# A change to a kernel

A Trainium2 kernel in raw Bass. Each change is traced through the code before it is run; then its result is given, and at the end why.

## The inputs

From the reference program:

~~~python
D_MODEL = 1024
BATCH = 1
SEQ = 2048
DEPTH = 1
D_LRU = D_MODEL // 2
D_CM = D_MODEL - D_LRU
D_MIX = D_LRU + D_CM
LRU_HEADS = 8
LRU_HEAD_DIM = D_LRU // LRU_HEADS
CM_GROUPS = 8
CONV_SHORT = 4
CONV_LONG = 31
LRU_C = 8.0
D_FF = ((8 * D_MODEL + 3 * 256 - 1) // (3 * 256)) * 256
D_IN = 2 * D_LRU + 2 * D_CM
EPS = 1e-6
kernel_name = "hymba_style_rglru_conformer_hybrid"
_drawn_inputs = setup_inputs
def setup_inputs(seed: int = 0) -> dict:
    key = jax.random.key(seed)
    ks = jax.random.split(key, 24)
    f32 = jnp.float32
    def nrm(k, shape, fan_in, scale=1.0):
        return jax.random.normal(k, shape, f32) * (scale * fan_in ** -0.5)
    def gain(k, shape):
        return 1.0 + 0.05 * jax.random.normal(k, shape, f32)
    def bias(k, shape):
        return 0.02 * jax.random.normal(k, shape, f32)
    u = jax.random.uniform(ks[9], (DEPTH, D_LRU), f32, 0.9, 0.999)
    a0 = u ** (1.0 / LRU_C)
    lru_lambda = jnp.log(a0) - jnp.log1p(-a0)
    return {
        "x": jax.random.normal(ks[0], (BATCH, SEQ, D_MODEL), f32),
        "norm_mix": gain(ks[1], (DEPTH, D_MODEL)),
        "w_in": nrm(ks[2], (DEPTH, D_MODEL, D_IN), D_MODEL),
        "conv4_w": nrm(ks[3], (DEPTH, CONV_SHORT, D_LRU), CONV_SHORT),
        "conv4_b": bias(ks[4], (DEPTH, D_LRU)),
        "gate_a_w": nrm(ks[5], (DEPTH, LRU_HEADS, LRU_HEAD_DIM, LRU_HEAD_DIM), LRU_HEAD_DIM),
        "gate_a_b": bias(ks[6], (DEPTH, D_LRU)),
        "gate_x_w": nrm(ks[7], (DEPTH, LRU_HEADS, LRU_HEAD_DIM, LRU_HEAD_DIM), LRU_HEAD_DIM),
        "gate_x_b": bias(ks[8], (DEPTH, D_LRU)),
        "lru_lambda": lru_lambda,
        "dw31_w": nrm(ks[10], (DEPTH, CONV_LONG, D_CM), CONV_LONG),
        "dw31_b": bias(ks[11], (DEPTH, D_CM)),
        "cm_ln_g": gain(ks[12], (DEPTH, D_CM)),
        "cm_ln_b": bias(ks[13], (DEPTH, D_CM)),
        "out_norm_lru": gain(ks[14], (DEPTH, D_LRU)),
        "out_norm_cm": gain(ks[15], (DEPTH, D_CM)),
        "w_out": nrm(ks[16], (DEPTH, D_MIX, D_MODEL), D_MIX, 0.5),
        "norm_ffn": gain(ks[17], (DEPTH, D_MODEL)),
        "w_gate": nrm(ks[18], (DEPTH, D_MODEL, D_FF), D_MODEL),
        "w_up": nrm(ks[19], (DEPTH, D_MODEL, D_FF), D_MODEL),
        "w_down": nrm(ks[20], (DEPTH, D_FF, D_MODEL), D_FF, 0.5),
        "norm_final": gain(ks[21], (D_MODEL,)),
    }
def setup_inputs(seed=0):
    import zlib
    import numpy as np
    out = dict(_drawn_inputs(seed))
    spreads = {}
    factors = {'gate_a_b': 8.0,
     'gate_x_b': 8.0,
     'dw31_b': 4.316,
     'cm_ln_g': 2.988,
     'cm_ln_b': 8.0,
     'out_norm_lru': 4.092,
     'out_norm_cm': 3.473,
     'norm_ffn': 3.088}
    for name, (base, spread) in spreads.items():
        noise = np.random.default_rng([zlib.crc32(name.encode()), seed]).standard_normal(out[name].shape)
        drawn = base * np.exp(spread * noise) if base else spread * noise
        out[name] = __import__('jax').numpy.asarray(drawn.astype(out[name].dtype))
    for name, factor in factors.items():
        out[name] = (out[name] * factor).astype(out[name].dtype)
    return out
~~~

## The kernel

This version passes the check below. Parts that the changes do not touch are left out, as marked.

~~~python
from contextlib import ExitStack
import concourse.bass as bass
from concourse import mybir
ALU = mybir.AluOpType
ACT = mybir.ActivationFunctionType
F32 = mybir.dt.float32
F32R = mybir.dt.float32r
BF16 = mybir.dt.bfloat16
P = 128
TILE = 512
KIB = 1024
EPS = 1e-6
LRU_C = 8.0
SCRATCH = 1024
def hybrid_block(nc, x, norm_mix, w_in, conv4_w, conv4_b, gate_a_w, gate_a_b, gate_x_w, gate_x_b,
                 lru_lambda, dw31_w, dw31_b, cm_ln_g, cm_ln_b, out_norm_lru, out_norm_cm,
                 w_out, norm_ffn, w_gate, w_up, w_down, norm_final, out):
    S, D = x.shape[1], x.shape[2]
# ... lines 19 to 24 left out
    HALF = 2 * TILE
    NH = S // HALF
# ... lines 27 to 29 left out
    UNITS = NH * NJ
    PPAIRS = 2 * UNITS
    FI = F // P // 2
# ... lines 33 to 35 left out
    assert D == 2 * CH == 1024 and F % (2 * P) == 0 and S == NH * HALF and NH == 2
# ... lines 37 to 50 left out
    h2_scr = nc.dram_tensor("h2_scr", [NH, P, KD, HALF], F32).ap()
    hs_scr = nc.dram_tensor("hs_scr", [4, P, KD // 2, TILE], F32).ap()
    f_scr = nc.dram_tensor("f_scr", [8, FI, P, NH, TILE], F32).ap()
    x2_scr = nc.dram_tensor("x2_scr", [NT, P, D], F32).ap()
    with ExitStack() as ctx:
# ... lines 56 to 58 left out
        def sem(name):
            return ctx.enter_context(nc.semaphore(name))
# ... lines 61 to 73 left out
        gt = at("gt", [P, 2, HALF], F32, 56 * KIB)
# ... lines 75 to 78 left out
        fs = at("fs", [P, 5, TILE], F32, 204 * KIB)
# ... lines 80 to 143 left out
        WD = {1: ((0, 0), (1, 1), ALU.add), 2: ((0, 0),), 3: ((0, 1), (1, 1), ALU.subtract),
              4: ((1, 0), (0, 0), ALU.subtract), 5: ((1, 1),), 6: ((0, 0), (0, 1), ALU.add), 7: ((1, 0), (1, 1), ALU.add)}
        PLUS, MINUS = ALU.add, ALU.subtract
# ... lines 147 to 170 left out
        acc = ctx.enter_context(nc.psum_tensor("acc", [P, HALF], F32))
# ... lines 172 to 183 left out
        s_act = sem("act_step")
        s_gws = sem("gate_weights_split")
        s_x = [sem(f"x_loaded{s}") for s in range(3)]
        s_std = sem("std_ready")
        s_xn = sem("x_normed")
        s_hhi = sem("h_hi_ready")
        s_hlo = sem("h_lo_ready")
        s_aux_done = [sem(f"aux_done{b}") for b in range(2)]
        s_rr = sem("r_ready")
        s_w = [sem(f"w_loaded{s}") for s in range(2)]
        s_whi = sem("w_hi_ready")
        s_wlo = sem("w_lo_ready")
        s_pair = [sem(f"pair_done{b}") for b in range(4)]
        s_free = [sem(f"pair_free{b}") for b in range(4)]
        s_tap0 = sem("tap0_done")
        s_prod = sem("short_products_ready")
        s_cadd = sem("short_taps_added")
        s_two = sem("two_minus_p_ready")
        s_conv4 = sem("conv4_done")
        s_chi = sem("c_hi_ready")
        s_clo = sem("c_lo_ready")
        s_glu = sem("glu_done")
        s_conv31 = sem("conv31_done")
        s_te = sem("tanh_and_exp_ready")
        s_p = sem("one_minus_a_ready")
        s_q = sem("a2_minus_one_ready")
        s_root = sem("root_ready")
        s_a = sem("a_ready")
        s_ir = sem("i_ready")
        s_ic = sem("ic_done")
        s_sic = sem("sqrt_times_ic")
        s_h = sem("scan_done")
        s_hl = sem("last_state_kept")
        s_fin = sem("unit_final")
        s_dst = [sem(f"d_stored{s}") for s in range(2)]
        s_yst = [sem(f"y_stored{s}") for s in range(2)]
        s_nld = [sem(f"norm_loaded{m}") for m in range(S // TILE)]
        s_fold = sem("chunks_summed")
        s_mean = sem("mean_done")
        s_dc = sem("centred")
        s_sq = sem("squares_ready")
        s_var = sem("var_done")
        s_nstd = sem("ln_std")
        s_dn = sem("ln_scaled")
        s_ysw = sem("swish_done")
        s_sq2 = sem("squares2_ready")
        s_sqy = sem("squares_lru_ready")
        s_rm1 = sem("rms_cm_done")
        s_rm2 = sem("rms_lru_done")
        s_rsty = sem("rms_lru_read")
        s_rsts = sem("rms_cm_read")
        s_rms = sem("rms_ready")
        s_yswst = [sem(f"swish_stored{m}") for m in range(S // TILE)]
        s_yl = [sem(f"y_loaded{s}") for s in range(2)]
        s_yhi = sem("y_hi_ready")
        s_ylo = sem("y_lo_ready")
        s_out = [sem(f"out_bank_done{b}") for b in range(4)]
        s_outf = [sem(f"out_bank_read{b}") for b in range(4)]
        s_xr = [sem(f"residual_loaded{n}") for n in range(4)]
        s_tr = [sem(f"turned{b}") for b in range(2)]
        s_std2 = sem("std2_ready")
        s_hn = sem("hn_ready")
        s_h2c = sem("h2_copied")
        s_h2st = [sem(f"h2_stored{n}") for n in range(2)]
        s_x2st = [sem(f"x2_stored{n}") for n in range(2)]
        s_a0 = sem("first_half_loaded")
        s_sum0 = sem("first_half_sums")
        s_ald = [sem(f"a_loaded{n}") for n in range(7)]
        s_ahi = sem("a_hi_ready")
        s_alo_pool = sem("a_lo_by_pool")
        s_alo_dve = sem("a_lo_by_dve")
        s_mraw = [sem(f"matrix_loaded{b}") for b in range(2)]
        s_t = sem("weight_sums")
        s_mhi = sem("matrix_hi_ready")
        s_mlo = sem("matrix_lo_ready")
        s_pr = [sem(f"product_done{n}") for n in range(7)]
        s_copy = sem("psum_copied")
        s_c = sem("quarter_summed")
        s_silu = sem("silu_done")
# ... lines 263 to 270 stand in the diff
        s_dld = [sem(f"down_operands_loaded{n}") for n in range(2)]
        s_dhi = sem("down_hi_ready")
        s_dlo = sem("down_lo_ready")
        s_down = sem("down_done")
        s_downf = sem("down_read")
        s_x2ld = [sem(f"x2_loaded{r}") for r in range(2)]
        s_fsq = sem("final_row_ready")
        s_ost = sem("out_stored")
        MH = 2 * FI
        MATS = NH * MH
        QUADS = (1, 2, 3, 4)
        N0 = NJ + 1
        SCAN_AT, CENTRE_AT, LATE_AT = 22, 16, 27
        W_OUT_AT = (12, 14, 17, 19)
        CENTRE_AT_LAST, ROW0_AT = 16, 24
        X_NORM_AT = (7, 8, 9, 10, 12, 13, 14, 15)
        X_LO_AT = (9, 10, 11, 12, 14, 15, 16, 17)
        SCAN_AT_LAST = 11
        NORM_STEP = {2: 2, 3: 5}
        TURN_FIRST = {(1, 0, 0): 0, (1, 0, 4): 1, (1, 1, 0): 2, (1, 1, 4): 3}
        TURN_REST = {(0, 0, 1): 4, (0, 0, 5): 5, (0, 1, 1): 6, (0, 1, 5): 7}
        GATES_REST = (0, 0, 5)
        NORM_BETWEEN = (0, 1, 2)
        LOAD_AT, SUM_AT = 10, (12, 13)
        A_LO_POOL = {(0, 0): 1, (0, 1): 2, (0, 6): 3}
        A_LO_DVE = {(0, 2): 1, (0, 3): 2, (0, 4): 3, (0, 5): 4}
        A_LO_DVE.update({(1, n): 5 + n for n in range(7)})
        def copied(m, what):
            return 3 * m + {"y": 1, "p5": 2, "u2": 3}[what]
        def summed_quarter(m, what):
            return 3 * m + {"11": 1, "12": 2, "22": 3}[what]
        def aux_x(g):
            return g if g < TPH else g + NS * (NJ - 1)
        def aux_g(u, st):
            return (TPH if u < NJ - 1 else NT) + NS * u + st
        FOLDS = [(0, "mean"), (0, "lru"), (0, "var"), (1, "var"), (1, "cm")]
        FOLDS += [(2, "mean"), (2, "var"), (2, "lru"), (3, "mean"), (2, "cm"), (3, "var"), (3, "lru"), (3, "cm")]
        def folded(m, what):
            return 2 * (FOLDS.index((m, what)) + 1)
        def yb(w):
            return w % 2 + 2 * (w // TPH)
        AUX_USES = NT + NS * UNITS
        def w_out_gain(k):
            return col(k % NJ, R_ONL if k < NJ else R_ONC)
        block = ctx.enter_context(nc.Block())
        @block.sync
        def _(sp_):
            def load_pair_from(q, a, b):
                sp_.dma_start(w_raw[q % 2][:, 0], a).then_inc(s_w[q % 2], 16)
                sp_.dma_start(w_raw[q % 2][:, 1], b).then_inc(s_w[q % 2], 16)
            def load_pair(q):
                u, which = divmod(q, 2)
                j = u % NJ
                if q >= 2:
                    sp_.wait_ge(s_wlo, q - 1)
                c0 = 2 * CH * (1 - which) + j * P
                load_pair_from(q, w_in_r[:, :, c0:c0 + P], w_in_r[:, :, c0 + CH:c0 + CH + P])
            def load_x(g):
                if g >= 3:
                    sp_.wait_ge(s_aux_done[1], aux_x(g - 3) + 1)
                sp_.dma_start(xt[g % 3][:, :], xr[g]).then_inc(s_x[g % 3], 16)
            def store_d(u):
                h, j = divmod(u, NJ)
                sp_.wait_ge(s_conv31, u + 1)
                sp_.dma_start(d_scr[j, :, h * HALF:(h + 1) * HALF], dst[u % 2][:, :]).then_inc(s_dst[u % 2], 16)
            def store_y(u):
                h, j = divmod(u, NJ)
                sp_.wait_ge(s_fin, u + 1)
                sp_.dma_start(y_scr[j, :, h * HALF:(h + 1) * HALF], gel[u % 2][:, :]).then_inc(s_yst[u % 2], 16)
            load_x(0)
            sp_.dma_start(g_row[:, :], norm_mix.broadcast_to([P, D])).then_inc(s_gmix, 16)
            load_x(1)
            load_x(2)
            load_pair(0)
            rows = [(dw31_w[0], R_DW, TAPS31), (dw31_b, R_DWB, 1), (conv4_w[0], R_C4, TAPS4), (conv4_b, R_C4B, 1),
                    (gate_a_b, R_BA, 1), (gate_x_b, R_BX, 1), (lru_lambda, R_LAM, 1), (cm_ln_g, R_LNG, 1),
                    (cm_ln_b, R_LNB, 1), (out_norm_lru, R_ONL, 1), (out_norm_cm, R_ONC, 1)]
            for src, r, n in rows:
                sp_.dma_start(par_rows[r:r + n, 0:CH], src).then_inc(s_par, 16)
# ... lines 350 to 400 left out
            def load_matrix(m, i=None):
# ... lines 402 to 404 left out
                if i is None:
# ... lines 406 to 491 left out
            def store_operand(m, h, i, at_step):
                step = FI * h + at_step
                source, done = {3: (gt[:, 0, 0:TILE], (s_fm, 3 * step + 1)), 4: (gt[:, 1, TILE:HALF], (s_fm, 3 * step + 3)),
                                1: (fs[:, 0], (s_fsp, 3 * step + 1)), 5: (fs[:, 1], (s_fsp, 3 * step + 2)),
                                7: (fs[:, 2], (s_fsp, 3 * step + 3)), 6: (fs[:, 3], (s_fsd, 2 * step + 1)),
                                2: (fs[:, 4], (s_fsd, 2 * step + 2))}[m]
                sp_.wait_ge(*done)
                sp_.dma_start(f_scr[m, i, :, h].rearrange("a p s -> (a p) s") if not isinstance(i, int)
                              else f_scr[m, i, :, h], source).then_inc(s_fst[m - 1], 16)
# ... lines 501 to 509 left out
            for h in range(NH):
# ... lines 511 to 530 left out
                if h + 1 < NH:
                    next_matrices(h, FI - 1, FI - 1)
                    sp_.wait_ge(s_qst, 64 * len(QUADS))
                    for n in range(7):
                        sp_.wait_ge(s_pr[n], MH)
                        source = {0: quarter(1, "A12"), 1: quarter(1, "A11"), 6: quarter(1, "A22")}.get(n)
                        sp_.dma_start(a_raw[n][:, :, :], hs_scr[n - 2] if source is None else source
# ... lines 538 to 541 left out
            def load_step(j):
                p, k = STEPS[j]
                m, (c0, c1) = DOWN_ORDER[p], CHUNKS[k]
                if p == 0 or k == 0:
                    sp_.wait_ge(s_fst[m - 1], 16 * (NH * FI - (j < 2)))
                if j >= 2:
                    sp_.wait_ge(s_dlo, 2 * (j - 1))
                sp_.dma_start(f_raw[j % 2][:, 0:c1 - c0].rearrange("p c (h s) -> p c h s", h=NH),
# ... lines 550 to 565 left out
            sp_.wait_ge(s_f21, NH * FI)
# ... lines 567 to 580 left out
        def _(pool):
# ... lines 582 to 593 left out
            def split_lo(q):
                pool.wait_ge(s_whi, q + 1)
                g.tensor_tensor(w_lo[q % 2][:, :, :, :], w_raw[q % 2][:, :, :, :], f32(w_hi[q % 2][:, :, :, :]),
                                ALU.subtract).then_inc(s_wlo, 1)
# ... lines 598 to 627 left out
            def short_sums(u):
# ... lines 629 to 631 left out
                g.tensor_tensor(c[:, :], c[:, :], prod[0][:, :], ALU.add).then_inc(s_cadd, 1)
                pool.wait_ge(s_cadd, 2 * u + 1)
                pool.wait_ge(s_prod, 3 * u + 2)
                g.tensor_tensor(c[:, :], c[:, :], prod[1][:, :], ALU.add).then_inc(s_cadd, 1)
                pool.wait_ge(s_cadd, 2 * u + 2)
                pool.wait_ge(s_prod, 3 * u + 3)
                g.tensor_tensor(c[:, :], c[:, :], prod[0][:, :], ALU.add).then_inc(s_conv4, 1)
# ... lines 639 to 642 left out
            def fold(m, what):
                into = ny[m] if what == "lru" else nsq[m]
                source = nd[m] if what == "mean" else into
                pool.wait_ge(*{"mean": (s_nld[m], 32), "lru": (s_sqy, m + 1), "var": (s_sq, m + 1),
                               "cm": (s_sq2, m + 1)}[what])
                g.tensor_tensor(into[:, 0:2], source[:, 0:2], source[:, 2:4], ALU.add).then_inc(s_fold, 1)
                pool.wait_ge(s_fold, folded(m, what) - 1)
                g.tensor_tensor(into[:, 0], into[:, 0], into[:, 1], ALU.add).then_inc(s_fold, 1)
            gated(0)
            for u in range(UNITS):
                if u == N0:
                    fold(0, "mean")
                if u == N0 + 1:
                    fold(0, "lru")
                    fold(0, "var")
                if 2 * u + 2 < PPAIRS:
                    split_lo(2 * u + 2)
                if u >= 1:
                    gated_input(u - 1)
                    decay(u - 1)
                    decay_square(u - 1)
                short_sums(u)
                if u >= 1:
                    scan_input(u - 1)
                pool.wait_ge(s_chi, u + 1)
                g.tensor_tensor(c_lo[:, :], cv[u % 2][:, :], f32(c_hi[:, :]), ALU.subtract).then_inc(s_clo, 1)
                if 2 * u + 3 < PPAIRS:
                    split_lo(2 * u + 3)
                if u + 1 < UNITS:
                    gated(u + 1)
                if u >= 1:
                    output(u - 1)
            def y_lo_part(w):
                pool.wait_ge(s_yhi, w + 1)
                g.tensor_tensor(y_lo[yb(w)][:, :, :], y_raw[yb(w)][:, :, :], f32(y_hi[yb(w)][:, :, :]),
                                ALU.subtract).then_inc(s_ylo, 1)
            def raw_lo(m, b):
                pool.wait_ge(s_mhi, 2 * m + 1)
                g.tensor_tensor(b_lo[b][:, :, :, :], m_raw[b][:, 0:3], f32(b_hi[b][:, :, :, :]), ALU.subtract
                                ).then_inc(s_mlo, 1)
            def sums_lo(m, b):
                pool.wait_ge(s_mhi, 2 * m + 2)
                g.tensor_tensor(t_lo[b][:, :, :, :], t_sum[b][:, :, :, :], f32(t_hi[b][:, :, :, :]), ALU.subtract
                                ).then_inc(s_mlo, 1)
            def a_low(n):
                pool.wait_ge(s_ahi, n + 1)
                g.tensor_tensor(a_lo[n][:, :, :], a_raw[n][:, :, :], f32(a_hi[n][:, :, :]), ALU.subtract
                                ).then_inc(s_alo_pool, 1)
            gated_input(UNITS - 1)
            pool.wait_ge(s_yst[0], 16 * UNITS // 2)
            y_lo_part(0)
            decay(UNITS - 1)
            decay_square(UNITS - 1)
            y_lo_part(1)
            scan_input(UNITS - 1)
            fold(1, "var")
            y_lo_part(2)
            output(UNITS - 1)
            fold(1, "cm")
            for w in range(3, NT):
                if w == NT - 1:
                    raw_lo(0, 0)
                    pool.wait_ge(s_sum0, 4)
                    a_low(0)
                y_lo_part(w)
                for m, first in NORM_STEP.items():
                    if w == {2: 3, 3: 5}[m]:
                        fold(m, "mean")
                    if w - first == 2:
                        fold(m, "var")
                        fold(m, "lru")
                    if w - first == 4:
                        fold(m, "cm")
            def hidden(m, i, n):
                c, st, source, what = ((0, 0, y2s, "11"), (1, 0, u2s, "12"), (1, 1, p5s, "22"))[n]
                tile = gt[:, c, st * TILE:(st + 1) * TILE]
                pool.wait_ge(s_c, summed_quarter(m, what))
                pool.wait_ge(s_silu, 4 * i + n + 1)
                g.tensor_tensor(tile, tile, source[:, :], ALU.mult).then_inc(s_fm, 1)
            def quad_sums(k):
                pool.wait_ge(s_qld, 64 * (k + 1))
                for n, (into, x1, op, x2_, waits) in enumerate(((3, 2, ALU.add, 3, 0), (2, 0, ALU.subtract, 2, 1),
                                                                (0, 3, ALU.subtract, 0, 2), (1, 1, ALU.subtract, 0, 3))):
# ... lines 726 to 742 stand in the diff
                    raw_lo(m + 1, 0)
                else:
                    f_low(0)
                hidden(m, i, 0)
                if not last:
                    sums_lo(m + 1, 0)
                else:
# ... lines 750 to 757 stand in the diff
                pool.wait_ge(s_dhi, 2 * j + 1)
                g.tensor_tensor(f_lo[j % 3][:, 0:n], f_raw[j % 2][:, 0:n], f32(f_hi[j % 3][:, 0:n]), ALU.subtract
                                ).then_inc(s_dlo, 1)
            def wd_low(j):
                c = step_chunks(j)
                n = c[1] - c[0]
                pool.wait_ge(s_dhi, 2 * j + 2)
                g.tensor_tensor(wd_lo[j % 3][:, 0:n], wd_raw[j % 2][:, 0, 0:n], f32(wd_hi[j % 3][:, 0:n]), ALU.subtract
                                ).then_inc(s_dlo, 1)
            a_low(1)
            sums_lo(0, 0)
            for h in range(NH):
                first = MH * h
                for i in range(QUADS[-1] + 1 if h == 0 else 0):
                    gate_block(first + 2 * i, FI * h + i if i else None, i == 1)
                    if h == 0 and i == 0:
                        a_low(6)
                    up_block(first + 2 * i + 1, FI * h + i, first=h == 0 and i == 0)
                    if i in QUADS:
                        quad_sums(QUADS.index(i))
                with pool.Fori(QUADS[-1] + 1 if h == 0 else 0, FI - 1) as i:
                    gate_block(2 * i + first, i + FI * h)
                    up_block(2 * i + first + 1, i + FI * h)
                gate_block(first + MH - 2, FI * (h + 1) - 1)
# ... lines 782 to 788 stand in the diff
        @block.scalar
        def _(act):
            a = nc.scalar
            steps = [0]
            def step(ins):
                steps[0] += 1
                ins.then_inc(s_act, 1)
                act.wait_ge(s_act, steps[0])
            def split_hi(q):
                act.wait_ge(s_w[q % 2], 32 * (q // 2 + 1))
                if q >= 2:
                    act.wait_ge(s_pair[3], q - 1)
                a.copy(w_hi[q % 2][:, :, :, :], w_raw[q % 2][:, :, :, :]).then_inc(s_whi, 1)
            def x_std(g):
                act.wait_ge(s_x[g % 3], 16 * (g // 3 + 1))
                step(a.activation(junk[:, :], xt[g % 3][:, :], ACT.Square, accum_out=ssq[:, g:g + 1]))
                a.activation(rstd[:, g:g + 1], ssq[:, g:g + 1], ACT.Sqrt, bias=eps[:, 0:1], scale=1.0 / D).then_inc(s_std, 1)
            def x_hi(g):
                i = g % TPH
                for b in range(2):
                    act.wait_ge(s_aux_done[b], aux_x(g) + 1)
                    if g == TPH and b == 0:
                        act.wait_ge(s_pair[1], PPAIRS // NH)
                    if g == TPH + TPH // 2 and b == 0:
                        act.wait_ge(s_pair[3], PPAIRS // NH)
                    a.copy(h_hi[:, 4 * b:4 * b + 4, i * P:(i + 1) * P],
                           ps[6 + b].rearrange("p (k s) -> p k s", k=4)).then_inc(s_hhi, 1)
            def squares_lru(m):
                act.wait_ge(s_nld[m], 32)
                a.activation(ny[m][:, :, :], ny[m][:, :, :], ACT.Square).then_inc(s_sqy, 1)
            def squares_cm(m):
                act.wait_ge(s_dc, m + 1)
                a.activation(nsq[m][:, :, :], nd[m][:, :, :], ACT.Square).then_inc(s_sq, 1)
            def norm_std(m, bank):
                act.wait_ge(s_var, m + 1)
                a.activation(nrs[m][:, :], ps[bank], ACT.Sqrt, bias=eps[:, 0:1]).then_inc(s_nstd, 1)
            def norm_rms_lru(m, bank):
                act.wait_ge(s_rm2, m + 1)
                a.activation(rms[:, 8 * m:8 * m + 8:2], ps[bank][:, 0:4], ACT.Sqrt, bias=eps[:, 0:1]).then_inc(s_rsty, 1)
            def norm_rms_cm(m, bank):
                act.wait_ge(s_rm1, m + 1)
                a.activation(rms[:, 8 * m + 1:8 * m + 8:2], ps[bank][:, 0:4], ACT.Sqrt, bias=eps[:, 0:1]).then_inc(s_rsts, 1)
            def norm_swish(m):
                act.wait_ge(s_dn, m + 1)
                for j in range(NJ):
                    a.activation(nd[m][:, j], nd[m][:, j], ACT.Silu, scale=col(j, R_LNG), bias=col(j, R_LNB)
                                 ).then_inc(s_ysw, 1)
                act.wait_ge(s_ysw, NJ * (m + 1))
                a.activation(nsq[m][:, :, :], nd[m][:, :, :], ACT.Square).then_inc(s_sq2, 1)
            def evacuate(u, st, first):
                s = u % 2
                cols = slice(st * TILE, (st + 1) * TILE)
                done = 2 * u + (1 if first else 2)
                act.wait_ge(s_pair[2 * st], done)
                if first:
                    if st == 0 and u >= 2:
                        act.wait_ge(s_conv31, u - 1)
                        act.wait_ge(s_glu, (NS + 1) * (u - 1))
                    a.copy(glu[s][:, PAD31 + st * TILE:PAD31 + (st + 1) * TILE], ps[2 * st]).then_inc(s_free[2 * st], 1)
                else:
                    if st == 0 and u >= 1:
                        act.wait_ge(s_prod, (TAPS4 - 1) * u)
                    a.copy(xl[:, PAD4 + st * TILE:PAD4 + (st + 1) * TILE], ps[2 * st]).then_inc(s_free[2 * st], 1)
                    if st == NS - 1:
                        tap0(u)
                        short_product(u, 1)
                        short_product(u, 2)
                act.wait_ge(s_pair[2 * st + 1], done)
                if first:
                    if u >= 1:
                        act.wait_ge(s_glu, (NS + 1) * (u - 1) + st + 1)
                    a.activation(sg[:, cols], ps[2 * st + 1], ACT.Sigmoid).then_inc(s_free[2 * st + 1], 1)
                else:
                    if st == 0 and u >= 2:
                        act.wait_ge(s_yst[s], 16 * (u // 2))
                    a.activation(gel[s][:, cols], ps[2 * st + 1], ACT.Gelu_apprx_tanh).then_inc(s_free[2 * st + 1], 1)
            def tap0(u):
                h, j = divmod(u, NJ)
                halo = xh[:, j * PAD4:(j + 1) * PAD4]
# ... lines 868 to 1072 left out
            def silu(i, n):
                c, st, what = ((0, 0, "11"), (1, 0, "12"), (1, 1, "22"))[n]
                tile = gt[:, c, st * TILE:(st + 1) * TILE]
                act.wait_ge(s_c, summed_quarter(2 * i, what))
                a.activation(tile, tile, ACT.Silu).then_inc(s_silu, 1)
            def silu21(i, first=False):
                act.wait_ge(s_pr[6], 2 * i + 1)
                if not first:
                    act.wait_ge(s_fsd, 2 * i)
                a.activation(gt[:, 0, TILE:HALF], BANK_X[0], ACT.Silu).then_inc(s_silu, 1)
            def copy_y(m, i, b, first=False):
# ... lines 1084 to 1086 left out
                elif not first:
                    act.wait_ge(s_fm, 3 * i - 2)
                a.copy(y2s[:, :], BANK_Y).then_inc(s_copy, 1)
            def copy_p5(m, i, b, first=False):
# ... lines 1091 to 1093 left out
                elif not first:
                    act.wait_ge(s_fm, 3 * i)
                a.copy(p5s[:, :], BANK_Z).then_inc(s_copy, 1)
            def copy_u2(m, i, b, first=False):
# ... lines 1098 to 1100 left out
                elif not first:
                    act.wait_ge(s_fm, 3 * i - 1)
# ... lines 1103 to 1106 left out
            def gate_block(m, i, first=False, starts=None):
# ... lines 1108 to 1115 left out
                if starts is None:
# ... lines 1117 to 1127 left out
                if starts is not None:
# ... lines 1129 to 1166 left out
            for h in range(NH):
# ... lines 1168 to 1191 left out
        def _(dve):
# ... lines 1193 to 1205 left out
            def x_lo(g):
                i = g % TPH
                for b in range(2):
                    dve.wait_ge(s_hhi, 2 * g + b + 1)
                    cols = slice(i * P, (i + 1) * P)
                    v.tensor_tensor(h_lo[:, 4 * b:4 * b + 4, cols], ps[6 + b].rearrange("p (k s) -> p k s", k=4),
                                    f32(h_hi[:, 4 * b:4 * b + 4, cols]), ALU.subtract).then_inc(s_hlo, 1)
# ... lines 1213 to 1219 left out
            def decay_rate():
# ... lines 1221 to 1223 left out
                step(v.tensor_scalar(z[:, :], e[:, :], 2.0, None, ALU.add))
# ... lines 1225 to 1228 left out
                step(v.tensor_scalar(poly[:, :], z2[:, :], 1.0 / (2 * top + 1), 1.0 / (2 * top - 1), ALU.mult, ALU.add))
                for n in range(top - 2, -1, -1):
                    step(v.tensor_tensor(poly[:, :], poly[:, :], z2[:, :], ALU.mult))
                    step(v.tensor_scalar(poly[:, :], poly[:, :], 1.0 / (2 * n + 1), None, ALU.add))
                step(v.tensor_tensor(poly[:, :], poly[:, :], z[:, :], ALU.mult))
                step(v.tensor_scalar(z2[:, :], lam, -1.0, 0.0, ALU.mult, ALU.max))
                step(v.scalar_tensor_tensor(out=poly[:, :], in0=poly[:, :], scalar=2.0, in1=z2[:, :],
                                            op0=ALU.mult, op1=ALU.add))
                v.tensor_scalar(rate[:, :], poly[:, :], LRU_C / 2, None, ALU.mult).then_inc(s_rate, 1)
                v.tensor_scalar(rate2[:, :], poly[:, :], -LRU_C, None, ALU.mult).then_inc(s_rate, 1)
            def gate_weights_lo():
                dve.wait_ge(s_gws, 1)
                v.tensor_tensor(gw_lo[:, :, :, :], gw_raw[:, :, :, :], f32(gw_hi[:, :, :, :]), ALU.subtract
# ... lines 1242 to 1253 left out
            def norm_centre(m, bank):
                dve.wait_ge(s_mean, m + 1)
                v.tensor_tensor(nd[m][:, :, :], nd[m][:, :, :], ps[bank][:, None, :].broadcast_to([P, NJ, TILE]),
                                ALU.subtract).then_inc(s_dc, 1)
# ... lines 1258 to 1267 left out
            def scan(u):
# ... lines 1269 to 1274 left out
                v.tensor_tensor_scan(cv[s][:, :], uw[:, :], su[:, :], 0.0 if h == 0 else hl[:, j:j + 1],
                                     ALU.mult, ALU.add).then_inc(s_h, 1)
# ... lines 1277 to 1279 left out
            def w_out_lo(n):
                q = PPAIRS + n
                dve.wait_ge(s_whi, q + 1)
                for e in range(2):
                    k = 2 * n + e
                    ins = v.scalar_tensor_tensor(out=wo_lo[:, k], in0=w_raw[q % 2][:, e].rearrange("p k c -> p (k c)"),
                                                 scalar=w_out_gain(k), in1=f32(wo_hi[:, k]),
                                                 op0=ALU.mult, op1=ALU.subtract)
                ins.then_inc(s_wlo, 1)
            def add_row(w, between=None):
# ... lines 1290 to 1295 left out
                for group in range(2):
                    if group and between:
                        between()
                    for dh in range(2):
# ... lines 1300 to 1304 left out
                        v.scalar_tensor_tensor(out=line[:, cols], in0=ps[e],
                                               scalar=rms[:, 2 * w + group:2 * w + group + 1],
                                               in1=line[:, cols], op0=ALU.mult, op1=ALU.add).then_inc(s_outf[e], 1)
            def conv31(u):
# ... lines 1309 to 1311 left out
                for k in range(TAPS31):
# ... lines 1313 to 1333 left out
                    if k == 0:
# ... lines 1335 to 1337 left out
                        ins = v.tensor_scalar(acc[:, :], t[:, 0:HALF], col(j, R_DW), col(j, R_DWB), ALU.mult, ALU.add)
                    else:
# ... lines 1340 to 1342 left out
                        into = dst[u % 2] if k == TAPS31 - 1 else acc
                        ins = v.scalar_tensor_tensor(out=into[:, :], in0=t[:, k:k + HALF], scalar=col(j, R_DW + k),
                                                     in1=acc[:, :], op0=ALU.mult, op1=ALU.add)
# ... lines 1346 to 1354 left out
            def a_low(h, n):
                dve.wait_ge(s_ahi, 7 * h + n + 1)
                v.tensor_tensor(a_lo[n][:, :, :], a_raw[n][:, :, :], f32(a_hi[n][:, :, :]), ALU.subtract
                                ).then_inc(s_alo_dve, 1)
            def first_half_sum(n):
                into, x1, op, x2_ = ((2, 5, ALU.add, 6), (5, 1, ALU.subtract, 5), (3, 2, ALU.subtract, 1),
                                     (4, 0, ALU.subtract, 3))[n]
                if n == 0:
                    dve.wait_ge(s_a0, 64)
                else:
                    dve.wait_ge(s_sum0, n)
                v.tensor_tensor(a_raw[into][:, :, :], a_raw[x1][:, :, :], a_raw[x2_][:, :, :], op
                                ).then_inc(s_sum0, 1)
            def weight_sum(m, b, n, loaded=None):
                t, raw = t_sum[b], m_raw[b]
                into = t[:, (0, 2, 1, 3)[n]]
                if n == 0:
                    dve.wait_ge(s_mraw[b], 64 * loaded)
                if n >= 2:
                    dve.wait_ge(s_t, 4 * m + n)
                in0, in1 = ((raw[:, 3], raw[:, 1]), (raw[:, 2], raw[:, 3]), (raw[:, 2], t[:, 0]),
                            (raw[:, 0], t[:, 1]))[n]
                v.tensor_tensor(into, in0, in1, ALU.subtract).then_inc(s_t, 1)
            def first_weight_sums():
                for n in range(4):
                    weight_sum(0, 0, n, 1)
            for w in range(NT):
                if w:
                    add_row(w, first_weight_sums if w == NT - 1 else None)
                if w == 0:
                    norm_scale(1)
                if w == NT - 1:
                    a_low(0, 2)
                dve.wait_ge(s_std2, w + 1)
                step(v.reciprocal(rstd[:, w:w + 1], rstd[:, w:w + 1]))
                if w == 0:
                    dve.wait_ge(s_gmix, 32)
                    dve.wait_ge(s_rm1, 1)
                if w >= 2:
                    dve.wait_ge(s_tr[1], w - 1)
                v.scalar_tensor_tensor(out=hn[w % 2][:, :], in0=row[w % 4][:, :], scalar=rstd[:, w:w + 1],
                                       in1=g_row[:, :], op0=ALU.mult, op1=ALU.mult).then_inc(s_hn, 1)
                for m, first in NORM_STEP.items():
                    if w - first == 0:
                        norm_centre(m, 4)
                    if w - first == 2:
                        norm_scale(m)
                    if w - first == 4:
                        norm_rms(m)
                if w in SUM_AT:
                    for n in range(2):
                        first_half_sum(2 * SUM_AT.index(w) + n)
            BANK_X = (ps[5], ps[1])
            def sum11(m, i, b, first=False):
                dve.wait_ge(s_pr[1], m + 1)
                dve.wait_ge(s_copy, copied(m, "y"))
                if not b and not first:
                    dve.wait_ge(s_fst[2], 16 * i)
                    dve.wait_ge(s_fsp, 3 * i - 1)
                    dve.wait_ge(s_fsd, 2 * i - 1)
                v.tensor_tensor(y2s[:, :] if b else gt[:, 0, 0:TILE], y2s[:, :], BANK_X[b], ALU.add).then_inc(s_c, 1)
            def sum12(m, i, b, first=False):
                dve.wait_ge(s_pr[4], m + 1)
                dve.wait_ge(s_copy, copied(m, "u2"))
                if not b and not first:
                    dve.wait_ge(s_fsp, 3 * i)
                v.tensor_tensor(u2s[:, :] if b else gt[:, 1, 0:TILE], u2s[:, :], ps[0], ALU.add).then_inc(s_c, 1)
            def sum22(m, i, b, first=False):
                dve.wait_ge(s_pr[5], m + 1)
                dve.wait_ge(s_copy, copied(m, "p5"))
                if not b and not first:
                    dve.wait_ge(s_fst[3], 16 * i)
                    dve.wait_ge(s_fsp, 3 * i)
                    dve.wait_ge(s_fsd, 2 * i)
                v.tensor_tensor(p5s[:, :] if b else gt[:, 1, TILE:HALF], p5s[:, :], BANK_X[b], ALU.add
                                ).then_inc(s_c, 1)
            def hidden21(i):
                tile = gt[:, 0, TILE:HALF]
                dve.wait_ge(s_pr[6], 2 * i + 2)
                dve.wait_ge(s_silu, 4 * i + 4)
                v.tensor_tensor(tile, tile, BANK_X[1], ALU.mult).then_inc(s_f21, 1)
            def f_sum6(i, first=False):
                dve.wait_ge(s_f21, i + 1)
                dve.wait_ge(s_fm, 3 * i + 1)
# ... lines 1439 to 1444 stand in the diff
                    dve.wait_ge(s_fst[1], 16 * i)
                v.tensor_tensor(fs[:, 4], gt[:, 0, TILE:HALF], gt[:, 1, TILE:HALF], ALU.add).then_inc(s_fsd, 1)
            def matrix_block(m, i, b, first=False, count=None, last=False, early=(), late=(), second=False):
                if first and not b:
                    sum11(m, i, b, first)
                    for n in early:
                        a_low(0, n)
                    for n in range(2):
                        dve.wait_ge(s_x2st[n], 16 * NT // 2)
                    for n in range(4):
                        weight_sum(m + 1, 1 - b, n, count)
                else:
                    dve.wait_ge(s_pr[6], m)
                    if not last:
                        weight_sum(m + 1, 1 - b, 0, count)
                    if not b:
                        hidden21(i - 1)
                        f_sum6(i - 1, second)
                    sum11(m, i, b, first)
                    if not last:
                        for n in range(1, 4):
                            weight_sum(m + 1, 1 - b, n)
# ... lines 1467 to 1477 stand in the diff
            matrix_block(0, 0, 0, first=True, count=1, early=(4, 5))
            matrix_block(1, 0, 1, first=True, count=2)
            for h in range(NH):
                if h:
                    matrix_block(MH, FI, 0, count=FI + 1, early=(3, 4, 5), late=(6,))
                    matrix_block(MH + 1, FI, 1, count=FI + 2)
                else:
                    matrix_block(2, 1, 0, count=2, second=True)
                    matrix_block(3, 1, 1, count=3)
                with dve.Fori(1 if h else 2, FI - 1) as i:
                    matrix_block(2 * i + MH * h, i + FI * h, 0, count=i + FI * h + 1)
                    matrix_block(2 * i + MH * h + 1, i + FI * h, 1, count=i + FI * h + 2)
                matrix_block(MH * (h + 1) - 2, FI * (h + 1) - 1, 0, count=FI * (h + 1))
                matrix_block(MH * (h + 1) - 1, FI * (h + 1) - 1, 1, count=FI * (h + 1) + 1, last=h + 1 == NH,
# ... lines 1492 to 1497 stand in the diff
                m, (c0, c1) = DOWN_ORDER[STEPS[j][0]], step_chunks(j)
                if len(WD[m]) > 1:
                    raw = wd_raw[j % 2]
                    dve.wait_ge(s_dld[j % 2], 16 * loads(j))
                    v.tensor_tensor(raw[:, 0, 0:c1 - c0], raw[:, 0, 0:c1 - c0], raw[:, 1, 0:c1 - c0], WD[m][2]
                                    ).then_inc(s_t, 1)
            def down_sums(p, e):
                m = DOWN_ORDER[p]
                dve.wait_ge(s_down, bank_done(p, e))
                if p < 2 and e == 0:
                    dve.wait_ge(s_x2ld[p], 16 * NB)
                for n, (r, dh, op) in enumerate(TO[m]):
                    tile = x2[row_tile(e, r)][:, dh * TILE:(dh + 1) * TILE]
                    ins = v.tensor_tensor(tile, tile, ps[DOWN[e]], op)
                ins.then_inc(s_downf, 1)
            def final_row(e, r):
                n = NB * (1 - r) + e
                tile = x2[row_tile(e, r)]
                if n == 0:
                    dve.wait_ge(s_gmix, 48)
                dve.wait_ge(s_std2, NT + n + 1)
                step(v.reciprocal(rstd[:, n:n + 1], rstd[:, n:n + 1]))
                v.scalar_tensor_tensor(out=tile[:, :], in0=tile[:, :], scalar=rstd[:, n:n + 1], in1=gfin[:, :],
                                       op0=ALU.mult, op1=ALU.mult).then_inc(s_fsq, 1)
            for j, (p, k) in enumerate(STEPS):
                if j + 2 < len(STEPS):
                    wd_sum(j + 2)
                if k == SPP - 1 and p < 6:
                    for e in range(NB):
                        down_sums(p, e)
                if p == 6 and k < 4:
                    for e in range(2):
                        final_row(2 * k + e, 1)
            for e in range(NB):
                down_sums(6, e)
                if e >= 1:
                    final_row(e - 1, 0)
            final_row(NB - 1, 0)
        @block.tensor
        def _(pe):
            def product(bank, lhs, rhs, chunks, start=True, stop=True, before=None, more=False):
                for n, c in enumerate(chunks):
                    if before:
                        before(c)
                    first, last = start and n == 0, stop and n == len(chunks) - 1
                    pe.matmul(bank, lhs[0](c), rhs[0](c), start=first, stop=False, skip_group_check=more)
                    pe.matmul(bank, lhs[0](c), rhs[1](c), start=False, stop=False, skip_group_check=more)
                    mm = pe.matmul(bank, lhs[1](c), rhs[0](c), start=False, stop=last, skip_group_check=more)
                return mm
            def pair(whi, wlo, hhi, hlo, used, tile_ready=None, turn=None):
                for st in range(NS):
                    cols = slice(st * TILE, (st + 1) * TILE)
                    if tile_ready:
                        tile_ready(st)
                    for e in range(2):
                        if used is not None:
                            pe.wait_ge(s_free[2 * st + e], used)
                        product(ps[2 * st + e],
                                (lambda k: whi[:, e, k], lambda k: wlo[:, e, k]),
                                (lambda k: hhi[:, k, cols], lambda k: hlo[:, k, cols]),
                                range(KD), before=turn and (lambda k: turn(st, e, k))).then_inc(s_pair[2 * st + e], 1)
            def turn_x(g):
                pe.wait_ge(s_xn, g + 1)
                for b in range(2):
                    free_aux(b, aux_x(g))
                    for k in range(4):
                        c = (4 * b + k) * P
                        mm = pe.transpose(ps[6 + b][:, k * P:(k + 1) * P], xt[g % 3][:, c:c + P], ident[:, :])
                    mm.then_inc(s_aux_done[b], 1)
            def free_aux(b, use):
                turned = sum(aux_x(g) < use for g in range(NT))
                gates = sum(aux_g(u, st) < use for u in range(UNITS) for st in range(NS))
                if turned:
                    pe.wait_ge(s_hlo, 2 * (turned - 1) + b + 1)
                if gates:
                    pe.wait_ge(s_rr if b == 0 else s_ir, gates)
            def summed(m, what):
                if (m, what) in FOLDS:
                    pe.wait_ge(s_fold, folded(m, what))
# ... lines 1577 to 1609 left out
            def project(q):
# ... lines 1611 to 1616 left out
                def turn(st, e, k):
# ... lines 1618 to 1629 left out
                    if r == 2 * NJ - 1 and h + 1 < NH and (st, e, k) in TURN_FIRST:
# ... lines 1631 to 1719 left out
            def matrix_product(n, m, i, b, new_half=None, first=False):
                if new_half is not None:
# ... lines 1722 to 1766 left out
            for h in range(NH):
# ... lines 1768 to 1771 left out
                two_matrices(MH * (h + 1) - 2, FI * (h + 1) - 1, last=h + 1 == NH, next_half=None if h else 1)
# ... lines 1773 to 1779 left out
            def down_step(j):
                p, k = STEPS[j]
                pe.wait_ge(s_dlo, 2 * j + 2)
                for e in range(NB):
                    if j == 0 and e == 4:
                        pe.wait_ge(s_f21, NH * FI)
# ... lines 1786 to 1820 left out
~~~

## The check

Each version is built for the chip and then run in the instruction-level simulator with its race detector on. The run must end, and the outputs must be finite and agree with the reference within bounds. A version can fail by a data race, a semaphore race, a deadlock, NaN or inf, wrong values, a read of memory that it has not written, or a refusal by the build. The simulator fills memory that was never written with NaN and refuses most reads of bytes that still belong to an earlier tile. The race detector takes semaphore waits and drains, with what follows from them, as order. Queue order serves between TensorE's matmuls and transposes, except in the row-tile case below; on another engine it does not order a compute instruction's write after an earlier compute instruction's read, whatever the distance. It also counts as data races, when nothing orders them, two engines on one PSUM bank and 32-partition quadrant, reads included; two matmuls from different row tiles of one tiling mode into one bank and quadrant; and two Pool instructions in which different Q7 cores both read or both write the same 16 partitions, the cores being counted from each operand's start partition. A wait on an engine's compute instruction covers its earlier compute instructions. Most reads of SBUF or PSUM bytes last written under another tensor's name are refused, padding included.

## Change 1, to the kernel above

~~~diff
--- before.py
+++ after.py
@@ -263,8 +263,8 @@
         s_fm = sem("hidden_done")
         s_f21 = sem("hidden21_done")
         s_fst = [sem(f"f_stored{n}") for n in range(7)]
-        s_fsp = sem("f_sums_by_pool")
-        s_fsd = sem("f_sums_by_dve")
+        s_fsp = sem("f_sums_of_three")
+        s_fsd = sem("f_sums_with_21")
         s_qld = sem("quad_loaded")
         s_qs = sem("quad_summed")
         s_qst = sem("quad_stored")
@@ -726,17 +726,8 @@
                     if waits:
                         pool.wait_ge(s_qs, 4 * k + waits)
                     g.tensor_tensor(quad[:, into], quad[:, x1], quad[:, x2_], op).then_inc(s_qs, 1)
-            def f_sum(n, i, first=False):
-                into, c, st, op = ((0, 1, 1, ALU.add), (1, 1, 0, ALU.add), (2, 1, 1, ALU.subtract))[n]
-                one = gt[:, 1, 0:TILE] if n == 2 else gt[:, 0, 0:TILE]
-                pool.wait_ge(s_fm, 3 * i + 3)
-                if not first:
-                    pool.wait_ge(s_fst[(0, 4, 6)[n]], 16 * i)
-                g.tensor_tensor(fs[:, into], one, gt[:, c, st * TILE:(st + 1) * TILE], op).then_inc(s_fsp, 1)
             def gate_block(m, i=None, first=False):
                 raw_lo(m + 1, 1)
-                if i is not None:
-                    f_sum(2, i - 1, first)
                 sums_lo(m + 1, 1)
             def up_block(m, i, last=False, first=False):
                 if not last:
@@ -750,8 +741,6 @@
                     wd_low(0)
                 hidden(m, i, 1)
                 hidden(m, i, 2)
-                f_sum(0, i, first)
-                f_sum(1, i, first)
             def f_low(j):
                 c = step_chunks(j)
                 n = c[1] - c[0]
@@ -782,7 +771,6 @@
                 up_block(first + MH - 1, FI * (h + 1) - 1, last=h + 1 == NH)
             f_low(1)
             wd_low(1)
-            f_sum(2, NH * FI - 1)
             for j in range(2, len(STEPS)):
                 f_low(j)
                 wd_low(j)
@@ -1439,6 +1427,13 @@
                 if not first:
                     dve.wait_ge(s_fst[5], 16 * i)
                 v.tensor_tensor(fs[:, 3], gt[:, 0, TILE:HALF], gt[:, 0, 0:TILE], ALU.subtract).then_inc(s_fsd, 1)
+            def f_sum(n, i, first=False):
+                into, c, st, op = ((0, 1, 1, ALU.add), (1, 1, 0, ALU.add), (2, 1, 1, ALU.subtract))[n]
+                one = gt[:, 1, 0:TILE] if n == 2 else gt[:, 0, 0:TILE]
+                dve.wait_ge(s_fm, 3 * i + 3)
+                if not first:
+                    dve.wait_ge(s_fst[(0, 4, 6)[n]], 16 * i)
+                v.tensor_tensor(fs[:, into], one, gt[:, c, st * TILE:(st + 1) * TILE], op).then_inc(s_fsp, 1)
             def f_sum2(i, first=False):
                 dve.wait_ge(s_fm, 3 * i + 3)
                 if not first:
@@ -1467,11 +1462,17 @@
                     for n in early:
                         a_low(1, n)
                     if not b and not early:
+                        f_sum(2, i - 1, second)
                         f_sum2(i - 1, second)
+                if not b and early and not first:
+                    f_sum(2, i - 1)
                 sum12(m, i, b, first)
                 if not b and early and not first:
                     f_sum2(i - 1)
                 sum22(m, i, b, first)
+                if b:
+                    f_sum(0, i, first)
+                    f_sum(1, i, first)
                 for n in late:
                     a_low(1, n)
             a_low(0, 3)
@@ -1492,6 +1493,7 @@
                              early=(0, 1) if h + 1 < NH else (), late=(2,) if h + 1 < NH else ())
             hidden21(NH * FI - 1)
             f_sum6(NH * FI - 1)
+            f_sum(2, NH * FI - 1)
             f_sum2(NH * FI - 1)
             DOWN = (2, 3, 6, 7, 4, 5, 0, 1)
             def wd_sum(j):
~~~

### Trace

1. The diff, in order.
 - `s_fsp`, `s_fsd`: only the name strings change.
 - Pool: `f_sum` is deleted, with its waits on `s_fm` and `s_fst[0]`, `s_fst[4]`, `s_fst[6]`.
 - Pool `gate_block`: loses `f_sum(2, i - 1, first)`.
 - Pool `up_block`: loses `f_sum(0, ...)` and `f_sum(1, ...)`.
 - Pool tail: loses `f_sum(2, NH * FI - 1)`.
 - DVE: gains the same `f_sum`, which reads `gt` quarters, writes `fs[:, 0..2]` and increments `s_fsp`.
 - DVE `matrix_block`: with b=0, `f_sum(2, i - 1)` before `sum12`, in a plain and an `early` form; with b=1, `f_sum(0, i)` and `f_sum(1, i)` after `sum22`, before `late`.
 - DVE tail: `f_sum(2, NH * FI - 1)` between `f_sum6` and `f_sum2`.

2. Constants. D_FF = ((8192+767)//768)*256 = 2816, so FI = 11, MH = 22, NH = 2 and steps run 0..21. Final `s_fsp` is 66 and final `s_fsd` is 44.

3. Does every `f_sum` run exactly once, in the order 0, 1, 2 per step? SP expects `3 * step + 1` for 0, `+2` for 1, `+3` for 2.
 - `matrix_block(0,0,0,first=True,early=(4,5))` takes the first branch. Its `early` is set and `first` is true, so no f_sum runs.
 - `matrix_block(1,0,1,first=True)`: b=1 gives f_sum(0,0), f_sum(1,0), so `s_fsp` is 1, 2.
 - `matrix_block(2,1,0,second=True)`: no early, so f_sum(2,0,True) gives 3. Block 3 gives 4, 5.
 - Middle trip, h=0, i=5: block 10 gives f_sum(2,4) = 15; block 11 gives 16, 17.
 - Boundary: block 21 (i=10, b=1, early=(0,1), late=(2,)) gives 31, 32. Block 22 (i=11, b=0, early=(3,4,5)) uses the new early form, f_sum(2,10) = 33.
 - End: block 43 gives 64, 65; the tail gives 66.
 The counts agree, and a single engine raises the semaphore, so SP's thresholds still name the same instructions.

4. Could DVE wait on an `s_fsp` value that it raises only later, now that it is its own producer?
 - `sum11` at b=0 waits `s_fsp, 3 * i - 1`: i=1 needs 2, raised at the end of block 1. It also waits `s_fsd, 2 * i - 1`, and `f_sum6(i - 1, second)` stands just before it.
 - `sum12` at b=0 waits `3 * i`: i=1 needs 3, raised just before. For i=11 `sum12` needs 33, and the new early form also stands before it.
 - `sum22` waits `3 * i` and `s_fsd, 2 * i`. The first is met; for the second, `f_sum2(i - 1)` precedes `sum22` in both forms.
 No self-wait is unsatisfiable.

5. Could DVE's new wait `s_fm, 3 * i + 3` at the end of block b=1 close a cycle with Pool?
 - Pool's `hidden(m,i,2)` needs `s_c` at `summed_quarter(m, "22")`, raised by `sum22` directly before f_sum, and `s_silu` 4i+3. `silu(i,2)` needs the even matrix's sum22, which is older.
 - Ahead of it in `up_block` stand `raw_lo(m+1,0)` and `sums_lo(m+1,0)`. The second needs high halves of the weight sums of m+1, and `weight_sum(m + 1, 1 - b, 1..3)` ran earlier in the same DVE block.
 - At step 0 Pool also runs `a_low(6)` first. It waits `s_ahi`, which names no DVE work after sum22(1).
 - `silu21(i)` waits `s_fsd, 2 * i`, which f_sum2(i-1) raised in block b=0.
 The printed edges all point to earlier DVE work; most of ACT's block order is left out.

6. What of the last step, where Pool does `f_low(0)` and `wd_low(0)` around `hidden`? DVE block 43 stops at s_fm 66 until Pool gets through.
 - `f_low(0)` depends through ACT on `load_step(0)`, which waits `s_fst[m - 1], 16 * (NH * FI - (j < 2))` = 16*21. That covers stores through step 20.
 - Operand 7 of step 20 needs s_fsp 63, raised in block 42. Operands 6 and 2 of step 20 need f_sum6(20) and f_sum2(20), also in block 42.
 - `wd_sum` is called by DVE only for j ≥ 2 in the printed loop, so steps 0 and 1 do not need DVE for the weight.
 Hence Pool reaches hidden(21,2) without f_sum(0,21).

7. Could the `s_fst` waits block DVE? f_sum(0,i) waits `s_fst[0] >= 16 * i`: for i=5, 80, the stores of steps 0..4, whose last source is s_fsp 13. At the half boundary, f_sum(0,10) needs 160, while SP may be waiting at `s_pr[n], MH`. Product 6 of matrix 21 writes a bank whose reader `hidden21(10)` comes later; the product itself needs only older readers. `late=(2,)` follows f_sum, but feeds matrix 22, not 21. SP's exact placement of stores is left out (lines 501 to 530); no printed edge closes a cycle.

8. Are the reads of `gt` ordered on both sides? f_sum reads quarters written by Pool's `hidden`; s_fm at 3i+3 covers all three. Overwriters:
 - `sum11` writes `gt[:, 0, 0:TILE]`, read by f_sum 0 and 1; the wait at 3i-1 covers both.
 - `sum12` writes `gt[:, 1, 0:TILE]`, read by f_sum 1 and 2; 3i covers them.
 - `sum22` writes `gt[:, 1, TILE:HALF]`, read by f_sum 0 and 2; 3i covers them.
 These are DVE writes after DVE reads, which queue order would not close, but the explicit waits do. Trainium skill's VectorE page warns that the pipeline flush does not make a same-engine read-after-write safe, and no new same-engine dependence lacks a semaphore.

9. Are writes of `fs[:, 0..2]` ordered after what used those bytes? The previous contents are read by the store DMAs; a count of 16*i on `s_fst[0]`, `s_fst[4]`, `s_fst[6]` closes that. The Trainium skill's DMA page says only the full count of 16 means the data landed. For the first write, at i=0, `first` or `second` skips the wait and no store exists. Older occupants of the 204 KiB region: DVE gets Pool's knowledge through s_fm 3, raised after the point on Pool's queue where the old f_sum came.

10. Did anything use Pool's later increments as cover for the removed reads? `s_mlo` and `s_dlo` no longer imply f_sum through Pool's queue order. The printed overwriters of gt and fs all wait on `s_fsp`, `s_fsd` or `s_fst`. In the tail, f_sum2(21) now follows f_sum(2,21) on DVE, so its completion covers the latter. Addresses of the down-phase tiles are left out.

11. Legality: float32 SBUF tensor_tensor, both inputs at start partition 0, equal 512 widths, ADD or SUBTRACT. `second` and `first` are Python flags; `i` in Fori appears only in wait expressions. No Pool call to f_sum remains. Values and operand order are unchanged.

12. Weighing: the riskiest new access is f_sum(2,10) at the half boundary, closed by its early call before `sum12` and `pool`'s s_fm of 33. A hidden SP or ACT ordering could still stall DVE, but nothing printed does so. The forecast is that the version passes.

Verdict before the run: it passes the check (chance of passing: 86 in 100).

### Result

The version passed the check. It also gave the right result on a Trainium2 chip.

## Why change 1 passed

A near version deadlocked:

~~~text
DeadlockException: Deadlock detected!
simulate(): machine quiescent with 10 timeline(s) still parked — deadlock:
  Core 0: DVE waits for an instruction of its own.
  The program has branches, so an instruction said to be still to come may never run.
  Core 0: DVE is stuck at I-4999 (TensorTensor, kernel.py:1409): f_sums_of_three (Sem240) is 32 and must be >= 33. DVE I-5002 (TensorTensor, kernel.py:1436) would add 1, but comes 2 instructions after this wait, on the same engine; 9 more instructions would add to it.
[cut]
~~~

From that version to this one:

~~~diff
--- before.py
+++ after.py
@@ -1465,7 +1465,8 @@
                         f_sum(2, i - 1, second)
                         f_sum2(i - 1, second)
+                if not b and early and not first:
+                    f_sum(2, i - 1)
                 sum12(m, i, b, first)
                 if not b and early and not first:
-                    f_sum(2, i - 1)
                     f_sum2(i - 1)
                 sum22(m, i, b, first)
~~~

The easiest place to break was the half boundary, `matrix_block(MH, FI, 0, ..., early=(3, 4, 5), ...)`, with i = 11. Once `f_sum` runs on DVE, DVE both raises `s_fsp` and waits on it in `sum12`: `dve.wait_ge(s_fsp, 3 * i)`, here 33. Block 21 issues `f_sum(0, 10)` and `f_sum(1, 10)`, leaving 32. The missing increment is `f_sum(2, 10)`, which the early form issues before `sum12(m, i, b, first)`.

The near version issues it after `sum12`. Its message reports `f_sums_of_three` at 32, needing 33, with the next increment two instructions later on the same engine. The message names no function. The stuck instruction is likely `sum12`: `sum11` needs only 32, and `sum22`, which also needs 33, comes after `f_sum`.

The rule comes from the code and the message: an engine that works through its instructions in order cannot meet a wait whose increment it issues only later. In the other b = 0 blocks after block 0, whose `sum12` has no such wait, the same order holds through `if not b and not early:`, where `f_sum(2, i - 1, second)` precedes `sum12`.

The wait on `s_fsp` stays necessary: it keeps `sum12` from overwriting `gt[:, 1, 0:TILE]` before `f_sum` has read it. The passing version also gave the right result on the chip.

The trace in hindsight. Steps 3 and 4 decided it: 31, 32, then 33 before `sum12` at i = 11, exactly the count in the near version's message.

Step 9 is false at "raised after the point on Pool's queue where the old f_sum came": `hidden(m, i, 2)`, which raises `s_fm` to 3, came directly before the old `f_sum(0, i, first)`.

Step 10 is false at "all wait on `s_fsp`, `s_fsd` or `s_fst`": `hidden` waits on `s_c` and `s_silu`, `silu` on `s_c`, and `hidden21` on `s_pr[6]` and `s_silu`. For `hidden` and `silu` the order comes through `s_c`, raised by the b = 0 sums that carry those waits or by b = 1 sums that DVE issues after them.

Steps 5, 7, 9 and 10 rested partly on left-out lines. The pass settles their doubts for the simulator, and the chip run gave right values.

To carry over. When an instruction moves onto the engine that waits on its semaphore, check on every branch, the one-off boundary blocks included, that its increment is issued before the wait that needs it.
